# A change to a kernel

A Trainium2 kernel in Tile for eight cores. Each change is traced through the code before it is run; then its result is given, and at the end why.

## The inputs

From the reference program:

~~~python
D_MODEL = 1024
BATCH = 1
SEQ = 2048
DEPTH = 1
HEAD_DIM = 64
MIX_WIDTH = D_MODEL
FOURIER_WIDTH = MIX_WIDTH // 2
ATTN_WIDTH = MIX_WIDTH - FOURIER_WIDTH
N_FOURIER_GROUPS = FOURIER_WIDTH // HEAD_DIM
N_SLOTS = ATTN_WIDTH // HEAD_DIM
DILATED_CONFIGS = ((128, 1), (512, 4), (2048, 16))
N_CFG = len(DILATED_CONFIGS)
N_ATTN_HEADS = N_SLOTS * N_CFG
QKV_WIDTH = N_ATTN_HEADS * HEAD_DIM
IN_WIDTH = 2 * FOURIER_WIDTH + 3 * QKV_WIDTH + ATTN_WIDTH
SPLIT_POINTS = tuple(int(p) for p in np.cumsum([FOURIER_WIDTH, FOURIER_WIDTH, QKV_WIDTH, QKV_WIDTH, QKV_WIDTH]))
NORM_EPS = 1e-6
MASK_VALUE = -1e30
kernel_name = "hymba_fnet_longnet_encoder_block"
_drawn_inputs = setup_float32
def setup_float32(seed: int = 0) -> dict:
    key = jax.random.key(0)
    ks = jax.random.split(key, 7)
    x = jax.random.normal(ks[0], (BATCH, SEQ, D_MODEL), jnp.float32)
    norm_w = 1.0 + 0.02 * jax.random.normal(ks[1], (D_MODEL,), jnp.float32)
    w_in = jax.random.normal(ks[2], (D_MODEL, IN_WIDTH), jnp.float32) * D_MODEL ** -0.5
    q_norm_w = 1.0 + 0.02 * jax.random.normal(ks[3], (N_ATTN_HEADS, HEAD_DIM), jnp.float32)
    k_norm_w = 1.0 + 0.02 * jax.random.normal(ks[4], (N_ATTN_HEADS, HEAD_DIM), jnp.float32)
    w_fourier = jax.random.normal(ks[5], (N_FOURIER_GROUPS, HEAD_DIM, HEAD_DIM), jnp.float32) * HEAD_DIM ** -0.5
    w_out = jax.random.normal(ks[6], (MIX_WIDTH, D_MODEL), jnp.float32) * MIX_WIDTH ** -0.5
    return {"x": x, "norm_w": norm_w, "w_in": w_in, "q_norm_w": q_norm_w,
            "k_norm_w": k_norm_w, "w_fourier": w_fourier, "w_out": w_out}
def setup_float32(seed=0):
    import zlib
    import numpy as np
    out = dict(_drawn_inputs(seed))
    spreads = {}
    factors = {'norm_w': 5.991, 'q_norm_w': 8.0, 'k_norm_w': 8.0}
    for name, (base, spread) in spreads.items():
        noise = np.random.default_rng([zlib.crc32(name.encode()), seed]).standard_normal(out[name].shape)
        drawn = base * np.exp(spread * noise) if base else spread * noise
        out[name] = __import__('jax').numpy.asarray(drawn.astype(out[name].dtype))
    for name, factor in factors.items():
        out[name] = (out[name] * factor).astype(out[name].dtype)
    return out
def setup_inputs():
    return {k: jnp.asarray(v).astype(jnp.bfloat16) for k, v in setup_float32(0).items()}
~~~

## The kernel

This version passes the check below.

~~~python
import math
import ml_dtypes
import numpy as np
import concourse.bass as bass
from concourse import mybir
from concourse.libnrt import PhysicalAddress
from concourse.replica_groups import get_dma_mask_from_physical, logical_to_physical_core_id
BF = mybir.dt.bfloat16
FH = mybir.dt.float16
F32 = mybir.dt.float32
ACT = mybir.ActivationFunctionType
OP = mybir.AluOpType
GROUPS = [list(range(8))]
NEG = -1e30
def input_shard_spec():
    return {}
def _tables():
    p = np.arange(128)
    t = {}
    q = np.arange(128)[:, None]
    k = np.arange(256)[None, :] - 64
    rel = np.abs(k - q)
    bias = np.zeros((8, 128, 1664), np.float32)
    for s in range(8):
        for c, dil in enumerate((1, 4)):
            for v in range(3):
                b = np.where(rel <= 64, -(2.0 ** -(s + 1)) * dil * rel, NEG)
                if v == 1:
                    b[:, :64] = NEG
                if v == 2:
                    b[:, 192:] = NEG
                bias[s, :, c * 768 + v * 256:c * 768 + (v + 1) * 256] = b
        r3 = np.abs(q - np.arange(128)[None])
        bias[s, :, 1536:1664] = np.where(r3 <= 64, -(2.0 ** -(s + 1)) * 16 * r3, NEG)
    t["bias"] = bias
    cols = []
    at = {}
    def add(name, a):
        at[name] = (sum(c.shape[1] for c in cols), a.shape[1])
        cols.append(a.astype(np.float32))
    eye = np.eye(128)
    add("eye", eye)
    add("pair", ((p % 64)[:, None] == (p % 64)[None]) / 1024.0)
    add("ones", np.kron(np.eye(2), np.ones((64, 64))) / 64.0)
    add("f1m", (p // 16)[:, None] == np.arange(8)[None])
    add("f1r", (p % 16)[:, None] == np.arange(16)[None])
    add("f2m", (p // 4)[:, None] == np.arange(32)[None])
    add("f2r", (p % 4)[:, None] == np.arange(4)[None])
    add("b1m", (p % 8)[:, None] == np.arange(8)[None])
    add("b1r", (p // 8)[:, None] == np.arange(16)[None])
    add("b2m", (p % 32)[:, None] == np.arange(32)[None])
    add("b2r", (p // 32)[:, None] == np.arange(4)[None])
    kl, r = p // 16, p % 16
    k2, klc = p // 8, p % 8
    same = kl[:, None] == klc[None]
    ang = 2 * np.pi * r[:, None] * k2[None] / 16
    add("bc", np.cos(ang) * same)
    add("bs", np.sin(ang) * same)
    c64 = np.arange(64)
    a64 = 2 * np.pi * np.outer(c64, c64) / 64
    dd = np.zeros((128, 128))
    dd[:64, :64] = np.cos(a64)
    dd[:64, 64:] = -np.sin(a64)
    add("dd", dd)
    t["const"] = np.concatenate(cols, 1)
    t["at"] = at
    i = np.arange(128)
    ft = np.zeros((128, 16, 2, 128))
    for r_ in range(16):
        a = 2 * np.pi * ((16 * i + r_)[:, None] * i[None]) / 2048
        ft[:, r_, 0] = np.cos(a)
        ft[:, r_, 1] = np.sin(a)
    t["ft"] = ft
    return t
def kernel(tc, ins, outs):
    nc = tc.nc
    x = ins["x"][0]
    out = outs[0][0]
    w_in, w_out = ins["w_in"], ins["w_out"]
    T = _tables()
    bf = ml_dtypes.bfloat16
    d_bias = nc.inline_tensor(T["bias"].astype(bf), name="c_bias")
    d_const = nc.inline_tensor(T["const"].astype(bf), name="c_const")
    d_ft = nc.inline_tensor(T["ft"].astype(bf), name="c_ft")
    at = T["at"]
    ncst = T["const"].shape[1]
    d_turn = nc.dram_tensor("d_turn", [128, 16, 128], BF)
    d_v = nc.dram_tensor("d_v", [2560, 128], BF)
    with tc.sbuf_pool(name="sb", bufs=1) as sb, tc.sbuf_pool(name="wk", bufs=2) as wk, \
            tc.psum_pool(name="ps", bufs=3) as ps, tc.psum_pool(name="ps1", bufs=1) as ps1, \
            tc.psum_pool(name="ps2", bufs=2) as ps2:
        nc.scalar.add_instruction(mybir.InstLoadActFuncSet(
            name=nc.get_next_instruction_name(), engine=mybir.EngineType.Activation, act_func_set_id=6))
        x0 = sb.tile([128, 4, 1024], BF, name="x0", tag="P")
        cst = sb.tile([128, ncst], BF, name="cst")
        def load_x0(t, eng):
            eng.dma_start(out=x0[:, t, :], in_=x[t * 128:(t + 1) * 128, :])
        load_x0(0, nc.sync)
        load_x0(1, nc.scalar)
        nc.scalar.dma_start(out=cst[:, 0:256], in_=d_const[:, 0:256])
        pid = nc.sync.partition_id()
        def mm(*a, **k):
            tc.keep_in_program_order(nc.tensor.matmul(*a, **k))
        def keep(ins):
            tc.keep_in_program_order(ins)
        def tp(*a):
            tc.keep_in_program_order(nc.tensor.transpose(*a))
        xo = sb.tile([128, 4, 512], BF, name="xo")
        xv = x.rearrange("(j c i) (h f) -> c j h i f", j=4, c=8, h=2)
        def load_x(j):
            nc.sync.dma_start(out=xo[:, j, :], in_=xv[bass.ds(pid, 1), j].rearrange("a h i f -> (a h) i f"))
        load_x(1)
        load_x0(3, nc.sync)
        nwr = sb.tile([8, 128], BF, name="nwr")
        nc.scalar.dma_start(out=nwr[:], in_=ins["norm_w"].rearrange("(k p) -> k p", p=128))
        load_x0(2, nc.scalar)
        def C(name):
            a, n = at[name]
            return cst[:, a:a + n]
        eye = C("eye")
        def load_w(tile, slot, g):
            nc.sync.dma_start(
                out=tile[:, :, slot * 64:(slot + 1) * 64],
                in_=w_in.rearrange("(k p) f -> p k f", p=128)[:, :, bass.ds(pid * 64 + g * 512, 64)],
            )
        wt = {n: sb.tile([128, 8, 128], BF, name="w" + n) for n in "ABCG"}
        wv = sb.tile([128, 8, 256], BF, name="wv")
        bias = sb.tile([128, 1664], BF, name="bias")
        for i, g in enumerate((2, 3, 5, 6, 4, 7)):
            load_w(wt["ABC"[i // 2]], i % 2, g)
            if i == 1:
                nc.sync.dma_start(out=cst[:, 256:ncst], in_=d_const[:, 256:ncst])
            if i in (1, 3):
                load_x(2 + i // 2)
        hwr = sb.tile([1, 6, 64], BF, name="hwr")
        for i, n in enumerate(("q_norm_w", "k_norm_w")):
            nc.sync.dma_start(out=hwr[0:1, 3 * i:3 * i + 3, :], in_=ins[n].rearrange("(c s) d -> s c d", c=3)[bass.ds(pid, 1)])
        nc.sync.dma_start(out=bias[:], in_=d_bias[bass.ds(pid, 1), :, :].rearrange("a p f -> (a p) f"))
        def load_rest(after):
            load_x(0)
            for t in (wv[0:1, 0, 0:256:64], wt["G"][0:1, 0, 0:128:64], ft[0:1, 0, 0, 0:1], wfg[0:1, 0:1], zero[0:1, 0, 0:1]):
                nc.vector.tensor_copy(out=t, in_=after.to_broadcast([1, t.shape[1]]))
            for a in (0, 2304):
                nc.sync.dma_start(out=d_v[a:a + 256, :].rearrange("(a p) c -> p a c", p=128), in_=zero[:])
            for i, g in enumerate((8, 9, 10, 0)):
                load_w(wv, i, g)
            load_w(wt["G"], 0, 1)
            load_w(wt["G"], 1, 11)
            nc.sync.dma_start(out=ft[:], in_=d_ft[:, :, :, :])
            nc.sync.dma_start(out=wfg[:], in_=ins["w_fourier"][bass.ds(pid, 1), :, :].rearrange("a p f -> (a p) f"))
        wfg = sb.tile([64, 64], BF, name="wfg")
        zero = sb.tile([128, 2, 128], BF, name="zero")
        nc.gpsimd.memset(zero[:], 0.0)
        ft = sb.tile([128, 16, 2, 128], BF, name="ft", tag="t8")
        qk = sb.tile([128, 2048 + 2 * 2560 + 4096], FH, name="qk", tag="qk")
        q12 = qk[:, 0:2048]
        k1 = qk[:, 2048:4608]
        k2 = qk[:, 4608:7168]
        q3 = qk[:, 7168:9216]
        k3 = qk[:, 9216:11264]
        V1 = sb.tile([128, 17, 128], BF, name="V1")
        V2 = sb.tile([128, 20, 128], BF, name="V2")
        VU = sb.tile([128, 16, 192], BF, name="VU")
        V3 = VU[:, :, 0:128]
        U = VU[:, :, 128:192]
        eps = sb.tile([128, 1], F32, name="eps")
        nc.vector.memset(eps[:], 1e-6)
        one = sb.tile([1, 1], BF, name="one")
        nc.vector.memset(one[:], 1.0)
        nw = sb.tile([128, 8], F32, name="nw")
        hn = sb.tile([128, 4, 8, 512], FH, name="hn", tag="t32")
        pair = sb.tile([128, 128], F32, name="pair")
        ss = sb.tile([128, 4], F32, name="ss")
        rs = sb.tile([128, 4], F32, name="rs")
        lnx = sb.tile([128, 4], F32, name="lnx")
        mine = sb.tile([128, 4, 8, 64], FH, name="mine", tag="t4a")
        nat = sb.tile([128, 8, 2048], FH, name="nat", tag="big")
        natv = nat[:].rearrange("p k (j c t) -> p j k c t", j=4, c=8)
        cc_hn = tc.collective(replica_groups=GROUPS, shared_outs=[hn[:, 1:4]], sems=4)
        cc = cc_hn.__enter__()
        def square(j):
            sq = wk.tile([128, 512], F32, name="xsq", tag="wa")
            keep(nc.vector.tensor_tensor_reduce(
                out=sq[:], in0=xo[:, j, :], in1=xo[:, j, :], scale=1.0, scalar=0.0, op0=OP.mult, op1=OP.add,
                accum_out=ss[:, j:j + 1]))
        def mean(j, pm):
            mm(pm, lhsT=pair[:], rhs=ss[:, j:j + 1], start=True, stop=True)
            return pm
        def normalise(j, pm=None):
            if pm is None:
                pm = mean(j, ps2.tile([128, 1], F32, name="pm", tag="S")[:])
            keep(nc.scalar.activation(out=lnx[:, j:j + 1], in_=pm, func=ACT.Ln, bias=eps[:, 0:1]))
            keep(nc.scalar.activation(out=rs[:, j:j + 1], in_=lnx[:, j:j + 1], func=ACT.Exp, scale=-0.5))
            dj = wk.tile([128, 128], FH, name="dj")
            keep(nc.vector.tensor_scalar(out=dj[:], in0=eye, scalar1=rs[:, j:j + 1], scalar2=None, op0=OP.mult))
            return dj
        def flip(j, dj):
            pt = (ps2 if j > 1 else ps1).tile([128, 4, 128], F32, name="pt", tag="O" if j > 1 else "misc")
            for k in range(4):
                mm(pt[:, k, :], lhsT=xo[:, j, k * 128:(k + 1) * 128], rhs=dj[:], start=(k == 0), stop=(k == 3), skip_group_check=True)
            return pt
        def send(j, pt):
            keep(nc.vector.tensor_tensor(
                out=mine[:, j].rearrange("p (h k) t -> p k h t", h=2), in0=pt[:].rearrange("p k (h t) -> p k h t", h=2),
                in1=nw[:].rearrange("p (h k) -> p k h", h=2).unsqueeze(3).to_broadcast([128, 4, 2, 64]), op=OP.mult))
            inc = cc.remote_dma_broadcast_einops(
                hn[:, j], mine[:, j].rearrange("p k t -> p (k t)"), remote_sem=cc.sems[j], repeat="R p f -> S p R f")
            cc.wait_inc(cc.sems[j], inc, acquire=[hn[:, j]])
        sa = sb.tile([128, 4], F32, name="sa")
        sd = sb.tile([128, 4], F32, name="sd")
        s4 = sb.tile([128, 4], F32, name="s4")
        dg = sb.tile([128, 4, 128], FH, name="dg")
        keep(nc.gpsimd.memset(k1[64:128, :], 0.0))
        keep(nc.gpsimd.tensor_copy(out=pair[:], in_=C("pair")))
        keep(nc.gpsimd.memset(k2[0:64, :], 0.0))
        for k, lo in ((k1, 0), (k2, 64)):
            keep(nc.gpsimd.memset(k[lo:lo + 64, 0:256], 0.0))
            keep(nc.gpsimd.memset(k[lo:lo + 64, 2304:2560], 0.0))
        keep(nc.gpsimd.memset(k3[64:128, :], 0.0))
        p0 = [(ps, "mm"), (ps, "mm"), (ps, "mm"), (ps2, "S"), (ps2, "S"), (ps2, "O"), (ps2, "O")]
        p0 = [p.tile([128, 512], F32, name="p0", tag=t) for p, t in p0]
        def stand(k, t):
            mm(p0[k][:, t * 128:(t + 1) * 128], lhsT=x0[:, t, k * 128:(k + 1) * 128], rhs=dg[:, t, :],
               start=(t == 0), stop=(t == 3), skip_group_check=True)
        def lay(k):
            if k % 2:
                keep(nc.scalar.activation(out=nat[:, k, 0:512], in_=p0[k][:], func=ACT.Copy, scale=nw[:, k:k + 1]))
            else:
                keep(nc.vector.tensor_scalar(out=nat[:, k, 0:512], in0=p0[k][:], scalar1=nw[:, k:k + 1], scalar2=None, op0=OP.mult))
        def sumsq(t):
            c = slice(t, t + 1)
            ja = wk.tile([128, 512], F32, name="ja", tag="wb")
            keep(nc.scalar.activation(out=ja[:], in_=x0[:, t, 0:512], func=ACT.Square, accum_out=sa[:, c]))
            jd = wk.tile([128, 512], F32, name="jd", tag="wa")
            keep(nc.vector.tensor_tensor_reduce(
                out=jd[:], in0=x0[:, t, 512:1024], in1=x0[:, t, 512:1024], scale=1.0, scalar=0.0, op0=OP.mult, op1=OP.add,
                accum_out=sd[:, c]))
        def factor(a, b):
            keep(nc.vector.tensor_tensor(out=s4[:, a:b], in0=sa[:, a:b], in1=sd[:, a:b], op=OP.add))
            keep(nc.scalar.activation(out=s4[:, a:b], in_=s4[:, a:b], func=ACT.Ln, scale=1.0 / 1024, bias=eps[:, 0:1]))
            keep(nc.scalar.activation(out=s4[:, a:b], in_=s4[:, a:b], func=ACT.Exp, scale=-0.5))
        def diag(t):
            keep(nc.vector.tensor_scalar(out=dg[:, t, :], in0=eye, scalar1=s4[:, t:t + 1], scalar2=None, op0=OP.mult))
            for k in range(7):
                stand(k, t)
        sumsq(0)
        sumsq(1)
        factor(0, 1)
        square(1)
        diag(0)
        factor(1, 2)
        sumsq(2)
        diag(1)
        pw = ps1.tile([128, 9], F32, name="pw", tag="misc")
        mm(pw[:, 0:8], lhsT=nwr[:], rhs=eye[0:8, 0:8], start=True, stop=True)
        pm = mean(1, pw[:, 8:9])
        sumsq(3)
        factor(2, 4)
        diag(2)
        diag(3)
        keep(nc.vector.tensor_copy(out=nw[:], in_=pw[:, 0:8]))
        dj = normalise(1, pm)
        lay(0)
        lay(1)
        p0.append(ps.tile([128, 512], F32, name="p0", tag="mm"))
        for t in range(4):
            stand(7, t)
        pt = flip(1, dj)
        lay(2)
        lay(3)
        send(1, pt)
        for k in range(4, 8):
            lay(k)
        square(2)
        square(3)
        hw = sb.tile([128, 3], F32, name="hw")
        def head_weights():
            ph = ps1.tile([128, 3], F32, name="ph", tag="misc")
            for a in range(3):
                for h in range(2):
                    i = (0, 1, 3, 4, 2, 5)[2 * a + h]
                    mm(ph[h * 64:(h + 1) * 64, a:a + 1], lhsT=hwr[0:1, i, :], rhs=one[:], start=True, stop=True)
            nc.vector.tensor_copy(out=hw[:], in_=ph[:])
            nc.vector.tensor_scalar(out=hw[:, 0:1], in0=ph[:, 0:1], scalar1=0.125, scalar2=None, op0=OP.mult)
            nc.vector.tensor_scalar(out=hw[0:64, 2:3], in0=ph[0:64, 2:3], scalar1=0.125, scalar2=None, op0=OP.mult)
        def hview(j):
            return hn[:, j].rearrange("p c (k t) -> p c k t", k=8)
        def order(j):
            keep(nc.vector.tensor_copy(out=natv[:, j], in_=hview(j).rearrange("p c k t -> p k c t")))
        PP = sb.tile([128, 16, 640], BF, name="PP", tag="P")
        P1, P2, P3 = PP[:, :, 0:256], PP[:, :, 256:512], PP[:, :, 512:640]
        nm = sb.tile([128, 48], F32, name="nm")
        mb = sb.tile([128, 48], BF, name="mb")
        def soft(P, col, nk, bias_at, pS, idx):
            S = wk.tile([128, 256], F32, name="S", tag="S", bufs=4)
            i = nc.vector.tensor_tensor_reduce(
                out=S[:, 0:nk], in0=pS[:, 0:nk], in1=bias[:, bias_at:bias_at + nk], scale=-1.0, scalar=3e38,
                op0=OP.add, op1=OP.min, accum_out=nm[:, col:col + 1])
            if tight:
                keep(i)
            def expo():
                i = nc.scalar.activation(out=P[:, idx, :], in_=S[:, 0:nk], func=ACT.Exp, scale=-1.0, bias=nm[:, col:col + 1])
                if tight:
                    keep(i)
            expos.append(expo)
        tight = True
        expos = []
        def exps():
            while expos:
                expos.pop(0)()
        def att1(b):
            pS = ps2.tile([128, 256], F32, name="pS", tag="S")
            mm(pS[:], lhsT=q12[:, b * 128:(b + 1) * 128], rhs=k1[:, 192 + b * 128:448 + b * 128], start=True, stop=True)
            soft(P1, b, 256, {0: 256, 15: 512}.get(b, 0), pS, b)
        def att2(j, r4):
            pS = ps2.tile([128, 256], F32, name="pS", tag="S")
            q0 = j * 512 + r4
            mm(pS[:], lhsT=q12[:, q0:q0 + 509:4], rhs=k2[:, q0:q0 + 1021:4], start=True, stop=True)
            soft(P2, 16 + j * 4 + r4, 256, 768 + {0: 256, 3: 512}.get(j, 0), pS, j * 4 + r4)
        def att3(r):
            pS = ps2.tile([128, 256], F32, name="pS", tag="S")
            mm(pS[:, 0:128], lhsT=q3[:, r::16], rhs=k3[:, r::16], start=True, stop=True)
            soft(P3, 32 + r, 128, 1536, pS, r)
        def proj(wn, j, mid=None):
            pp = ps.tile([128, 512], F32, name="pp", tag="mm")
            for k in range(8):
                if mid:
                    mid(k)
                mm(pp[:], lhsT=wt[wn][:, k, :], rhs=hview(j)[:, :, k, :] if j else nat[:, k, 0:512], start=(k == 0), stop=(k == 7))
            return pp
        ones_b = C("ones")
        def finish(j, a, pp, sq, extra=()):
            pn = ps1.tile([128, 512], F32, name="pn", tag="misc")
            mm(pn[:], lhsT=ones_b, rhs=sq[:], start=True, stop=True)
            for f in extra:
                f()
            ln = wk.tile([128, 512], F32, name="ln", tag="wb")
            keep(nc.scalar.activation(out=ln[:], in_=pn[:], func=ACT.Ln, bias=eps[:, 0:1]))
            rr = wk.tile([128, 512], F32, name="rr", tag="wc")
            keep(nc.scalar.activation(out=rr[:], in_=ln[:], func=ACT.Exp, scale=-0.5))
            t0 = j * 512
            parts = [
                [(q12[:, t0:t0 + 512], 0, 128)],
                [(k1[0:64, 256 + t0:768 + t0], 0, 64), (k2[64:128, 256 + t0:768 + t0], 64, 128)],
                [(q3[:, t0:t0 + 512], 0, 128)],
            ][a]
            for dst, lo, hi in parts:
                keep(nc.vector.scalar_tensor_tensor(
                    out=dst, in0=pp[lo:hi, :], scalar=hw[lo:hi, a:a + 1], in1=rr[lo:hi, :], op0=OP.mult, op1=OP.mult))
            if a == 2:
                nc.sync.dma_start(out=k3[0:64, t0:t0 + 512], in_=q3[64:128, t0:t0 + 512])
        todo = []
        def score():
            if todo:
                f, *args = todo.pop(0)
                f(*args)
        prev = []
        def last(extra=()):
            while prev:
                finish(*prev.pop(0), extra)
        VS = sb.tile([128, 16, 128], BF, name="VS", tag="vs")
        pv = None
        def value(i, slots):
            nonlocal pv, tight
            if i % 2 == 0:
                pv = ps2.tile([128, 2, 256], F32, name="pv", tag="O")
            for k in range(8):
                if i == 0 and k == 6:
                    last()
                    tight = False
                if k in slots:
                    score()
                    exps()
                mm(pv[:, i % 2, :], lhsT=nat[:, k, i::16], rhs=wv[:, k, :], start=(k == 0), stop=(k == 7))
            if i % 2:
                nc.vector.tensor_copy(out=VU[:, i - 1:i + 1, 64:192], in_=pv[:, :, 128:256])
                nc.vector.tensor_copy(out=VS[:, i - 1:i + 1, :], in_=pv[:, :, 0:128])
            if i % 4 == 3:
                nc.sync.dma_start(out=d_v[256:2304, :].rearrange("(p r) c -> p r c", r=16)[:, i - 3:i + 1, :], in_=VS[:, i - 3:i + 1, :])
        def mid(k):
            if k == 6:
                last((score,))
        own = []
        def rest(k):
            mid(k)
            if k == 0:
                own[:] = [normalise(2), normalise(3)]
            if k == 4:
                for j in (2, 3):
                    send(j, flip(j, own[j - 2]))
                load_rest(mine[0:1, 3, 0, 0:1])
                for v in (V1, V2, V3):
                    keep(nc.gpsimd.memset(v[:, :, 0:64], 1.0))
        for j in range(4):
            for a, wn in enumerate("ABC"):
                pp = proj(wn, j, mid if j or a != 1 else rest)
                sq = wk.tile([128, 512], BF, name="sq")
                keep(nc.scalar.activation(out=sq[:], in_=pp[:], func=ACT.Square))
                exps()
                prev.append((j, a, pp, sq))
                if j == 0:
                    if a == 0:
                        head_weights()
                elif a == 1:
                    order(j)
            if j == 0:
                cc_hn.__exit__(None, None, None)
            todo += [(att1, b) for b in range(4 * j - 1, 4 * j + 3) if b >= 0]
            if j:
                todo += [(att2, j - 1, r4) for r4 in range(4)]
        todo += [(att1, 15)] + [(att2, 3, r4) for r4 in range(4)] + [(att3, r) for r in range(16)]
        wo = sb.tile([128, 8, 1024], BF, name="wo", tag="t32")
        wov = w_out.rearrange("(s g d) f -> s d g f", s=2, d=64)
        for s in range(2):
            nc.sync.dma_start(out=wo[s * 64:(s + 1) * 64, :, :], in_=wov[s])
        for i in range(16):
            value(i, (2, 4, 6) if i % 2 else (4, 6))
        def load_v():
            nc.sync.dma_start(out=V1[:, :, 64:128], in_=d_v[192:2368, 0:64].rearrange("(b p) c -> p b c", p=128))
        def load_v2():
            for j in range(5):
                nc.sync.dma_start(out=V2[:, j * 4:j * 4 + 4, 64:128], in_=d_v[j * 512:j * 512 + 512, 64:128].rearrange("(p r) c -> p r c", r=4))
        sg = sb.tile([128, 4, 512], BF, name="sg")
        gh = sb.tile([128, 4, 512], BF, name="gh")
        def gate(j, mid=None):
            pp = ps.tile([128, 512], F32, name="pp", tag="mm")
            for k in range(8):
                if k == 5 and mid:
                    mid()
                mm(pp[:], lhsT=wt["G"][:, k, :], rhs=nat[:, k, j * 512:j * 512 + 512], start=(k == 0), stop=(k == 7))
            return pp
        def keep_gate(j, pp):
            nc.vector.tensor_copy(out=gh[:, j, :], in_=pp[:])
        def silu(j):
            e1 = wk.tile([128, 512], F32, name="e1", tag="wa")
            tc.keep_in_program_order(nc.scalar.activation(out=e1[:], in_=gh[:, j, :], func=ACT.Exp, scale=-1.0))
            e2 = wk.tile([128, 512], F32, name="e2", tag="wb")
            nc.scalar.activation(out=e2[:], in_=e1[:], func=ACT.Ln, bias=1.0)
            e3 = wk.tile([128, 512], BF, name="e3", tag="sq")
            nc.scalar.activation(out=e3[:], in_=e2[:], func=ACT.Exp, scale=-1.0)
            nc.gpsimd.tensor_tensor(out=sg[:, j, :], in0=gh[:, j, :], in1=e3[:], op=OP.mult)
        while todo:
            score()
            exps()
        nc.vector.tensor_scalar(out=mb[:, 0:32], in0=nm[:, 0:32], scalar1=-1.0, scalar2=None, op0=OP.mult)
        l1 = sb.tile([128, 16, 8], BF, name="l1")
        nc.vector.tensor_tensor(
            out=l1[:], in0=mb[:, 0:16].unsqueeze(2).to_broadcast([128, 16, 8]),
            in1=C("f1m").unsqueeze(1).to_broadcast([128, 16, 8]), op=OP.mult)
        l2 = sb.tile([128, 4, 4, 32], BF, name="l2")
        for r4 in range(4):
            nc.vector.tensor_tensor(
                out=l2[:, r4], in0=mb[:, 16 + r4:32:4].unsqueeze(2).to_broadcast([128, 4, 32]),
                in1=C("f2m").unsqueeze(1).to_broadcast([128, 4, 32]), op=OP.mult)
        G = sb.tile([128, 16, 128], BF, name="G", tag="t4b")
        def fourier1(g):
            pg = ps.tile([128, 4, 2, 64], F32, name="pg", tag="mm")
            for b in range(4):
                r = g * 4 + b
                for z in range(2):
                    mm(pg[:, b, z, :], lhsT=ft[:, r, z, :], rhs=U[:, r, :], start=True, stop=True)
            nc.scalar.copy(out=G[:, g * 4:(g + 1) * 4, :], in_=pg[:].rearrange("p b z c -> p b (z c)"))
            if g % 2:
                nc.sync.dma_start(out=d_turn[:, g * 4 - 4:g * 4 + 4, :], in_=G[:, g * 4 - 4:g * 4 + 4, :])
        for g in range(4):
            fourier1(g)
        load_v()
        def turn1():
            nonlocal pl
            pl = ps1.tile([128, 2, 16], F32, name="pl", tag="misc")
            mm(pl[:, 0, :], lhsT=l1[:].rearrange("p b i -> p (b i)"), rhs=C("f1r"), start=True, stop=False, skip_group_check=True)
            for r4 in range(4):
                mm(pl[:, 1, r4::4], lhsT=l2[:, r4].rearrange("p j i -> p (j i)"), rhs=C("f2r"), start=False, stop=(r4 == 3), skip_group_check=True)
        def turn2():
            nonlocal pb
            pb = ps1.tile([128, 2, 16], F32, name="pb", tag="misc")
            mm(pb[:, 0, :], lhsT=b1[:].rearrange("p i r -> p (i r)"), rhs=C("b1r"), start=True, stop=False, skip_group_check=True)
            for r4 in range(4):
                mm(pb[:, 1, r4::4], lhsT=b2[:, r4].rearrange("p i q -> p (i q)"), rhs=C("b2r"), start=False, stop=(r4 == 3), skip_group_check=True)
        pl = pb = None
        pp = gate(0, turn1)
        nc.vector.tensor_scalar(out=mb[:, 32:48], in0=nm[:, 32:48], scalar1=-1.0, scalar2=None, op0=OP.mult)
        mt = sb.tile([128, 16], F32, name="mt")
        nc.vector.tensor_tensor(out=mt[:], in0=pl[:, 0, :], in1=mb[:, 32:48], op=OP.max)
        M = sb.tile([128, 16], BF, name="M")
        nc.vector.tensor_tensor(out=M[:], in0=pl[:, 1, :], in1=mt[:], op=OP.max)
        b1 = sb.tile([128, 8, 16], BF, name="b1")
        nc.vector.tensor_tensor(
            out=b1[:], in0=M[:].unsqueeze(1).to_broadcast([128, 8, 16]),
            in1=C("b1m").unsqueeze(2).to_broadcast([128, 8, 16]), op=OP.mult)
        b2 = sb.tile([128, 4, 32, 4], BF, name="b2")
        for r4 in range(4):
            nc.vector.tensor_tensor(
                out=b2[:, r4], in0=M[:, r4::4].unsqueeze(1).to_broadcast([128, 32, 4]),
                in1=C("b2m").unsqueeze(2).to_broadcast([128, 32, 4]), op=OP.mult)
        keep_gate(0, pp)
        silu(0)
        pp = gate(1, turn2)
        dm = sb.tile([128, 48], F32, name="dm")
        nc.vector.scalar_tensor_tensor(
            out=dm[:, 0:32], in0=nm[:, 0:32], scalar=-1.0, in1=pb[:].rearrange("p a b -> p (a b)"), op0=OP.mult, op1=OP.subtract)
        nc.vector.scalar_tensor_tensor(
            out=dm[:, 32:48], in0=nm[:, 32:48], scalar=-1.0, in1=M[:], op0=OP.mult, op1=OP.subtract)
        wc = sb.tile([128, 48], F32, name="wc")
        nc.scalar.activation(out=wc[:], in_=dm[:], func=ACT.Exp)
        keep_gate(1, pp)
        pwm = ps1.tile([128, 64], F32, name="pwm", tag="misc")
        mm(pwm[:], lhsT=C("dd")[0:64, :], rhs=wfg[:], start=True, stop=True)
        wm = sb.tile([128, 64], BF, name="wm")
        nc.vector.tensor_scalar(out=wm[:], in0=pwm[:], scalar1=1.0 / math.sqrt(2048 * 64), scalar2=None, op0=OP.mult)
        GT = sb.tile([128, 16, 192], BF, name="GT", tag="t6")
        d_kl = d_turn.rearrange("(kh kl) r c -> (kl r) kh c", kl=8)
        for h in range(2):
            nc.sync.dma_start(out=GT[:, h * 8:h * 8 + 8, 64:192], in_=d_kl[:, h * 8:h * 8 + 8, :])
        load_v2()
        def scale(P, i, col, eng):
            w = wc[:, col:col + 1]
            if eng == "A":
                nc.scalar.activation(out=P[:, i, :], in_=P[:, i, :], func=ACT.Copy, scale=w)
            else:
                e = nc.vector if eng == "D" else nc.gpsimd
                e.tensor_scalar(out=P[:, i, :], in0=P[:, i, :], scalar1=w, scalar2=None, op0=OP.mult)
        for i in range(16):
            scale(P3, i, 32 + i, "DA"[i % 2])
        silu(1)
        pp = gate(2)
        keep_gate(2, pp)
        def scale_group(g):
            for i in range(g * 4, g * 4 + 4):
                scale(P1, i, i, "D")
                scale(P2, i, 16 + i, "GAGD"[i % 4])
        big = sb.tile([128, 16384], BF, name="bg", tag="big")
        PT = big[:, 0:8192].rearrange("p (b q) -> p b q", q=128)
        P1T = PT[:, 0:32].rearrange("p (b h) q -> p b h q", h=2)
        P2T = PT[:, 32:64].rearrange("p (b h) q -> p b h q", h=2)
        P3T = sb.tile([128, 16, 128], BF, name="P3T")
        n = nb = 0
        def evac(dst, src):
            nonlocal n
            n += 1
            if n % 4 and n != 10:
                nc.vector.tensor_copy(out=dst, in_=src)
            else:
                nc.scalar.copy(out=dst, in_=src)
        def bank(shape):
            nonlocal nb
            nb += 1
            return ps2.tile(shape, BF, name="pT", tag="S")
        def trans3(g):
            pt = bank([128, 8, 128])
            for b in range(8):
                tp(pt[:, b, :], P3[:, g * 8 + b, :], eye)
            evac(P3T[:, g * 8:(g + 1) * 8, :], pt[:])
        def trans(g):
            scale_group(g)
            for P, PTx in ((P1, P1T), (P2, P2T)):
                pt = bank([128, 4, 2, 128])
                for b in range(4):
                    for h in range(2):
                        tp(pt[:, b, h, :], P[:, g * 4 + b, h * 128:(h + 1) * 128], eye)
                evac(PTx[:, g * 4:(g + 1) * 4], pt[:])
        trans3(0)
        trans3(1)
        pp = gate(3)
        keep_gate(3, pp)
        nc.vector.tensor_scalar(out=GT[:, :, 0:64], in0=GT[:, :, 128:192], scalar1=-1.0, scalar2=None, op0=OP.mult)
        trans(0)
        silu(2)
        y = sb.tile([128, 4, 512], BF, name="y", tag="vs")
        yg = sb.tile([128, 4, 8, 64], BF, name="yg", tag="t8")
        fin = sb.tile([128, 4, 512], BF, name="fin", tag="t4a")
        allo = [sb.tile([128, 2, 8, 512], BF, name="allo", tag="qk"),
                big[:, 8192:16384].rearrange("p (a c f) -> p a c f", a=2, c=8)]
        outv = out.rearrange("(j c i) f -> j i c f", j=4, c=8)
        PIECES = [(j, a, 256) for j in range(4) for a in (0, 256)]
        with tc.collective(replica_groups=GROUPS, shared_outs=[yg[:], allo[0][:], big[:, 8192:16384]], sems=5 + 2 * len(PIECES)) as cc:
            def weigh(j):
                po = ps2.tile([128, 512], F32, name="po", tag="O")
                ops = []
                for r in range(16):
                    ops.append((po[:, r::16], V3[:, r, :], P3T[:, r, j * 32:(j + 1) * 32]))
                for b in range(4):
                    for h in range(2):
                        ops.append((po[:, b * 128:(b + 1) * 128], V1[:, 4 * j + b + h, :], P1T[:, 4 * j + b, h, :]))
                for r4 in range(4):
                    for h in range(2):
                        ops.append((po[:, r4::4], V2[:, (j + h) * 4 + r4, :], P2T[:, 4 * j + r4, h, :]))
                for i, (o_, l_, r_) in enumerate(ops):
                    mm(o_, lhsT=l_, rhs=r_, start=(i == 0), stop=(i == len(ops) - 1), skip_group_check=True)
                ld = wk.tile([64, 512], F32, name="ld", tag="wb")
                rd = wk.tile([128, 512], F32, name="rd", tag="wc")
                ya = wk.tile([128, 512], BF, name="ya", tag="wa")
                parts = [slice(0, 512)] if j < 3 else [slice(0, 256), slice(256, 512)]
                for f in parts:
                    nc.scalar.activation(out=ld[:, f], in_=po[0:64, f], func=ACT.Ln)
                    nc.scalar.activation(out=rd[64:128, f], in_=ld[:, f], func=ACT.Exp, scale=-1.0)
                for f in parts:
                    nc.vector.tensor_tensor(out=ya[64:128, f], in0=po[64:128, f], in1=rd[64:128, f], op=OP.mult)
                    nc.vector.tensor_tensor(out=y[64:128, j, f], in0=ya[64:128, f], in1=sg[64:128, j, f], op=OP.mult)
            def mix(j):
                pf = ps.tile([64, 512], F32, name="pf", tag="mm")
                mm(pf[:], lhsT=wm[:], rhs=PQ[:, j * 512:(j + 1) * 512], start=True, stop=True)
                nc.vector.tensor_tensor(out=y[0:64, j, :], in0=pf[:], in1=sg[0:64, j, :], op=OP.mult)
            def swap(j):
                inc = cc.remote_dma_broadcast_einops(
                    yg[:, j], y[:, j, :].rearrange("p (c t) -> p c t", c=8), remote_sem=cc.sems[j], rearrange="R p S f -> S p R f",
                    local_sem=cc.sems[4])
                cc.wait_inc(cc.sems[j], inc, acquire=[yg[:, j]])
                if j == 3:
                    cc.wait_inc(cc.sems[4], 4 * nc.gpsimd.remote_dma_broadcast_local_sem_inc, acquire_for_writing=[y[:]])
            def project(j, a, n):
                pr = ps.tile([128, 512], F32, name="pr", tag="mm")
                for R in range(8):
                    for h in range(2):
                        mm(pr[h * 64:(h + 1) * 64, 0:n], lhsT=yg[:, j, R, :], rhs=wo[:, R, h * 512 + a:h * 512 + a + n],
                           start=(R == 0), stop=(R == 7), skip_group_check=True)
                nc.vector.tensor_tensor(out=fin[:, j, a:a + n], in0=pr[:, 0:n], in1=xo[:, j, a:a + n], op=OP.add)
            PQ = sb.tile([128, 2048], BF, name="PQ", tag="t4b")
            for be in range(4):
                pq = ps.tile([128, 512], F32, name="pq", tag="mm")
                pqv = pq[:].rearrange("p (k2 h kl) -> p k2 h kl", k2=16, h=4)
                for h in range(4):
                    kh = 4 * be + h
                    for z, (lo, tab) in enumerate(((64, "bc"), (0, "bs"))):
                        mm(pqv[:, :, h, :], lhsT=GT[:, kh, lo:lo + 128], rhs=C(tab).rearrange("p (k2 kl) -> p k2 kl", k2=16),
                           start=(h == 0 and z == 0), stop=(h == 3 and z == 1), skip_group_check=True)
                (nc.scalar.copy if be % 2 else nc.vector.tensor_copy)(out=PQ[:].rearrange("p (k2 g f) -> p g k2 f", k2=16, g=4)[:, be], in_=pq[:].rearrange("p (k2 f) -> p k2 f", k2=16))
            def gather(pieces):
                for arm in tc.SwitchCoreId([mybir.EngineType.Pool]):
                    base = arm.logical - arm.logical % 8
                    rank = arm.logical % 8
                    phys = [logical_to_physical_core_id(base + r, arm.node_id_4) for r in range(8)]
                    root = PhysicalAddress.from_phys(phys[0], node_id=arm.node_id_4)
                    for i in pieces:
                        j, a, n = PIECES[i]
                        there, here = cc.sems[5 + i], cc.sems[5 + len(PIECES) + i]
                        if rank:
                            mask = get_dma_mask_from_physical(phys[rank], phys[0])
                            cc.remote_dma(
                                allo[j // 2][:, j % 2, rank, a:a + n], fin[:, j, a:a + n], remote_sem=there, local_sem=here, pid=root.pnc, routing_id=root.rid,
                                dma_engine_mask=mask)
                            cc.wait_inc(here, mask.bit_count(), acquire_for_writing=[fin[:, j, a:a + n]])
                        else:
                            inc = sum(get_dma_mask_from_physical(p_, phys[0]).bit_count() for p_ in phys[1:])
                            cc.wait_inc(there, inc, acquire=[allo[j // 2][:, j % 2, :, a:a + n]])
            weigh(0)
            silu(3)
            trans(1)
            mix(0)
            swap(0)
            weigh(1)
            trans(2)
            mix(1)
            swap(1)
            mix(2)
            weigh(2)
            project(*PIECES[0])
            project(*PIECES[1])
            swap(2)
            gather([0, 1])
            trans(3)
            mix(3)
            weigh(3)
            swap(3)
            for i in range(2, len(PIECES)):
                project(*PIECES[i])
            gather(range(2, len(PIECES)))
        with tc.If(pid == 0):
            def store(i):
                j, a, n = PIECES[i]
                for h in range(2):
                    o, p = h * 512 + a, slice(h * 64, h * 64 + 64)
                    nc.sync.dma_start(out=outv[j, :, 1:8, o:o + n], in_=allo[j // 2][p, j % 2, 1:8, a:a + n])
            def own(j):
                nc.sync.dma_start(out=outv[j, :, 0, :].rearrange("i (h f) -> h i f", h=2), in_=fin[:, j, :])
            for i in (0, 1, 2, 3, 4, 5, 6, 7):
                if i in (0, 2, 6, 7):
                    own({0: 0, 2: 1, 6: 2, 7: 3}[i])
                store(i)
~~~

## The check

Each version is built for the chip and then run in the instruction-level simulator with its race detector on. The run must end, and the outputs must be finite and agree with the reference within bounds. A version can fail by a data race, a semaphore race, a deadlock, NaN or inf, wrong values, a read of memory that it has not written, or a refusal by the build. The simulator fills memory that was never written with NaN and refuses most reads of bytes that still belong to an earlier tile. Tile gives a tile its slot at its first write; tiles of one tag take their slots in the order in which the code first writes them, while other ready work may be reordered; a deadlock over slots is found when the kernel is built.

## Change 1, to the kernel above

~~~diff
--- before.py
+++ after.py
@@ -590,10 +590,11 @@
                 ld = wk.tile([64, 512], F32, name="ld", tag="wb")
                 rd = wk.tile([128, 512], F32, name="rd", tag="wc")
                 ya = wk.tile([128, 512], BF, name="ya", tag="wa")
+                pin = keep if j == 3 else lambda i: i
                 parts = [slice(0, 512)] if j < 3 else [slice(0, 256), slice(256, 512)]
                 for f in parts:
-                    nc.scalar.activation(out=ld[:, f], in_=po[0:64, f], func=ACT.Ln)
-                    nc.scalar.activation(out=rd[64:128, f], in_=ld[:, f], func=ACT.Exp, scale=-1.0)
+                    pin(nc.scalar.activation(out=ld[:, f], in_=po[0:64, f], func=ACT.Ln))
+                    pin(nc.scalar.activation(out=rd[64:128, f], in_=ld[:, f], func=ACT.Exp, scale=-1.0))
                 for f in parts:
                     nc.vector.tensor_tensor(out=ya[64:128, f], in0=po[64:128, f], in1=rd[64:128, f], op=OP.mult)
                     nc.vector.tensor_tensor(out=y[64:128, j, f], in0=ya[64:128, f], in1=sg[64:128, j, f], op=OP.mult)
@@ -608,12 +609,16 @@
                 cc.wait_inc(cc.sems[j], inc, acquire=[yg[:, j]])
                 if j == 3:
                     cc.wait_inc(cc.sems[4], 4 * nc.gpsimd.remote_dma_broadcast_local_sem_inc, acquire_for_writing=[y[:]])
-            def project(j, a, n):
+            def project(j, a, n, act=False):
                 pr = ps.tile([128, 512], F32, name="pr", tag="mm")
                 for R in range(8):
                     for h in range(2):
                         mm(pr[h * 64:(h + 1) * 64, 0:n], lhsT=yg[:, j, R, :], rhs=wo[:, R, h * 512 + a:h * 512 + a + n],
-                           start=(R == 0), stop=(R == 7), skip_group_check=True)
+                           start=(R == 0), stop=(R == 7 and not act), skip_group_check=True)
+                if act:
+                    mm(pr[:, 0:n], lhsT=eye, rhs=xo[:, j, a:a + n], start=False, stop=True, skip_group_check=True)
+                    keep(nc.scalar.copy(out=fin[:, j, a:a + n], in_=pr[:, 0:n]))
+                    return
                 nc.vector.tensor_tensor(out=fin[:, j, a:a + n], in0=pr[:, 0:n], in1=xo[:, j, a:a + n], op=OP.add)
             PQ = sb.tile([128, 2048], BF, name="PQ", tag="t4b")
             for be in range(4):
@@ -661,10 +666,12 @@
             trans(3)
             mix(3)
             weigh(3)
+            project(*PIECES[2], act=True)
+            gather([2])
             swap(3)
-            for i in range(2, len(PIECES)):
+            for i in range(3, len(PIECES)):
                 project(*PIECES[i])
-            gather(range(2, len(PIECES)))
+            gather(range(3, len(PIECES)))
         with tc.If(pid == 0):
             def store(i):
                 j, a, n = PIECES[i]
~~~

### Trace

1. The hunks, in order.
   - `weigh`: `pin` is `keep` for j == 3, otherwise the identity. It wraps the Ln and Exp on `ld` (tag wb) and `rd` (tag wc); operands are unchanged.
   - `project`: a new `act` argument. With it the R == 7 matmuls lose `stop`, a matmul of `eye` by `xo` is added into `pr` (PSUM tag mm), and a kept ScalarE copy replaces the VectorE add into `fin`.
   - Tail: piece 2 is projected with `act=True` after `weigh(3)`, `gather([2])` comes before `swap(3)`, and the last project loop and gather start at 3.

2. Pinning. For j = 3, `parts` is two slices, so the pinned order is Ln[0:256], Exp[0:256], Ln[256:512], Exp[256:512]. Could this order oppose a data or slot dependency? Each Exp reads the `ld` slice that the Ln just before it wrote. Earlier kept ScalarE work includes the first Exp of `silu(3)`, traced after `weigh(0)`; its inputs are `gh[:, 3]`, from `keep_gate(3, pp)`, older still. The slots of wb and wc are first written in code order, so the program's own serial order satisfies both the pins and the slots. No pinned instruction needs a later one. For j = 0, 1, 2 the lambda returns its argument and nothing changes.

3. Which piece is moved? `PIECES` is (0,0), (0,256), (1,0), (1,256), (2,0), (2,256), (3,0), (3,256), each of 256 columns. Piece 2 is (1, 0, 256). `project` therefore reads `yg[:, 1, R, :]`, filled by `swap(1)`, whose line `cc.wait_inc(cc.sems[j], inc, acquire=[yg[:, j]])` precedes it by several calls. It does not need `yg[:, 3]`, so placing it before `swap(3)` reads nothing unsent.

4. The accumulation group in `pr`.
   - At R = 0, h = 0 starts partitions 0:64 and h = 1 starts 64:128. By the Trainium skill's PSUM page, a start clears bits only over the bank's quadrants that are written, so h = 0 touches quadrants 0 and 1 and h = 1 touches 2 and 3. Neither clears the other.
   - R = 1 to 7 add.
   - The new line `mm(pr[:, 0:n], lhsT=eye, rhs=xo[:, j, a:a + n], start=False, stop=True, ...)` writes 128 partitions by 256 columns. Every bit there was set by the R = 0 matmuls, so it adds everywhere.
   - Does the missing `stop` at R = 7 matter? The same page says the last flag behaves as no flag, and the added matmul carries it, with `skip_group_check=True`.
   - These matmuls are kept in program order on TensorE, and that page states that matmuls complete in program order.

5. Is the added value right? `eye` is `cst[:, 0:128]`, bf16, 128 by 128, loaded at the start. `eye.T @ xo[:, 1, 0:256]` is the same bf16 block the VectorE add used as `in1`. The partition layout of `xo` is (h i), h times 64 plus i, matching `pr[h * 64:...]`. Products with 1 and 0 are exact, and PSUM is fp32, so the sum is the residual sum up to order of addition. N = 256 fp32 is 1 KiB, inside one bank. Both operands are bf16, contraction 128, legal. `xo` has an untagged single-buffer slot and is still read by later `project` calls, so its bytes are live.

6. The copy. `nc.scalar.copy(out=fin[:, 1, 0:256], in_=pr[:, 0:256])` reads PSUM and writes bf16 SBUF, which ScalarE may do. The `return` skips the VectorE add, so there is one writer. Is it ordered after the eye matmul? Both are accesses to tile `pr`, so Tile supplies the semaphore. The tag mm has three slots, and the first-write sequence is pf of `mix(3)`, then pr of piece 2, then pr of piece 3; reuse waits on the ScalarE reader. `keep` puts the copy after the pinned Exp of `weigh(3)`, which depends on `po`, whose matmuls precede in TensorE order. No cycle.

7. `gather([2])`. Indices: `there` is sems[7] and `here` is sems[15]; the collective has 5 + 16 = 21, so both exist. Piece 2 is dropped from the last gather, `range(3, 8)`, so each of these semaphores is used once per core; no count doubles. The destination is `allo[0][:, 1, rank, 0:256]`, unchanged. Its source `fin[:, 1, 0:256]` has been written by the ScalarE copy, a tracked tile access, before the send.

8. Can the cores wait in a ring? On Pool each core has swap(0), swap(1), swap(2), gather([0, 1]), gather([2]), swap(3), gather(3 to 7). Rank 0 blocks in gather([2]) until seven cores send piece 2. Each sender needs `yg[:, 1]`, which needs every core's `swap(1)`, all earlier on every Pool queue. A sender waits on `here`, met by its own DMA. Nothing in gather([2]) depends on any `swap(3)`. Rank 0's `swap(3)` may come later, and others wait for it in `yg[:, 3]`, but rank 0 needs nothing from them beyond piece 2 first.

9. `sems[4]`: still four broadcasts and one wait at j = 3 for 4 times the increment. The gather between swap(2) and swap(3) never touches it. `y[:, 3]` is written by `mix(3)` and `weigh(3)`, both before `swap(3)`, and the moved project does not write `y`.

10. The stores. `store(2)` reads `allo[0][p, 1, 1:8, 0:256]`, acquired by rank 0 in the earlier gather. `own(1)` reads `fin[:, 1, :]`: columns 0:256 from ScalarE and 256:512 from VectorE, both tracked. The loop `range(3, 8)` covers pieces 3 to 7, so all eight are projected and sent exactly once.

11. Weighing. The riskiest access is the eye matmul accumulating across two column groups; the `start=(R == 0)` matmuls having set bits over both halves closes it. The next is the reordered Pool wait, closed by piece 2 needing only `swap(1)`. No fault was found, so the forecast is that the check passes; the remaining doubt lies in how the builder treats the kept copy beside the switch.

Verdict before the run: it passes the check (chance of passing: 87 in 100).

### Result

The version passed the check.

## Why change 1 passed

A near version deadlocked:

~~~text
concourse.bass_interp.DeadlockException: Deadlock detected!
Core 0, ins I-3456, InstActivation from kernel.py::595 deadlocked waiting for instruction I-3457, InstActivation from kernel.py::596 to start in instruction I-3456
Core 0, ins I-3457, InstActivation from kernel.py::596 deadlocked waiting for instruction I-3456, InstActivation from kernel.py::595 to complete in instruction I-3457
Core 0, ins I-3458, InstActivation from kernel.py::595 deadlocked waiting for instruction I-3459, InstActivation from kernel.py::596 to start in instruction I-3458
[cut]
~~~

From that version to this one:

~~~diff
--- before.py
+++ after.py
@@ -591,11 +591,9 @@
                 rd = wk.tile([128, 512], F32, name="rd", tag="wc")
                 ya = wk.tile([128, 512], BF, name="ya", tag="wa")
+                pin = keep if j == 3 else lambda i: i
                 parts = [slice(0, 512)] if j < 3 else [slice(0, 256), slice(256, 512)]
                 for f in parts:
-                    a = nc.scalar.activation(out=ld[:, f], in_=po[0:64, f], func=ACT.Ln)
-                    b = nc.scalar.activation(out=rd[64:128, f], in_=ld[:, f], func=ACT.Exp, scale=-1.0)
-                    if j == 3:
-                        keep(a)
-                        keep(b)
+                    pin(nc.scalar.activation(out=ld[:, f], in_=po[0:64, f], func=ACT.Ln))
+                    pin(nc.scalar.activation(out=rd[64:128, f], in_=ld[:, f], func=ACT.Exp, scale=-1.0))
                 for f in parts:
                     nc.vector.tensor_tensor(out=ya[64:128, f], in0=po[64:128, f], in1=rd[64:128, f], op=OP.mult)
~~~

The easiest place to break was the pinning of Ln and Exp in `weigh` for j = 3. Exp reads the `ld` slice that Ln writes, so any edge making Ln wait for Exp closes a cycle. `pin(nc.scalar.activation(out=ld[:, f], ...))` pins Ln before Exp exists; Exp is pinned next, so order edges and data edges agree.

The near version created `a` and `b` first and only then called `keep(a)` and `keep(b)`. Its message names the pair: I-3456 (the `a` line) waits for I-3457 (the `b` line) to start, while I-3457 waits for I-3456 to complete. I-3458 waits for I-3459 likewise. Apart from `pin`, the operands and instructions are the same, so the time of the call decides. The rule, from the message and the differing lines: to pin an instruction in program order, `keep` must be called before another instruction on that engine is traced. It only calls `tc.keep_in_program_order`, whose body is not printed; likely that orders the instruction after the latest other one traced on its engine. Every other `keep` wraps its call or, in `soft`, follows it at once.

The moved piece holds too: `project(*PIECES[2], act=True)` reads `yg[:, 1]`, acquired in `swap(1)`, and the `eye` matmul adds where both halves are already written. A chip run of the near version: not run.

The trace in hindsight. The forecast was right. Step 2 decided the pins, but tested only the order of the instructions, not when `keep` is called relative to the next one traced, which is what the near version got wrong. Step 8 is false at "Rank 0 blocks in gather([2]) until seven cores send piece 2" and at "A sender waits on `here`": `cc.wait_inc` by default executes nothing and holds no engine; it makes this core's later accesses to the buffers in `acquire`, or its later writes to those in `acquire_for_writing`, wait. So "beyond piece 2 first" is false too: rank 0's `swap(3)` does not wait for piece 2. Its finding, no ring, stands. Step 11 repeats this as "the reordered Pool wait". The recounted semaphores 7 and 15 of 21 are right. The pass settles, in the simulator, the closing doubt about the kept copy beside the switch.

To carry over. When instructions are pinned into program order after creation, check that each pin is called before the next instruction on that engine is traced, not only that the pinned order matches the data order.
